# Final-layer output tail: one output part moved from the Vector engine to GpSimd, with shift rows copied out of PSUM by ScalarE and the store order rearranged

A Trainium2 kernel in raw Bass, reviewed for correctness before it was run.

## The reference

~~~python
import jax, jax.numpy as jnp
from jax import lax
import numpy as np
D_MODEL = 2048
BATCH = 1
SEQ = 256
DEPTH = 1
CHUNK = 64
MIX_WIDTH = D_MODEL
RET_HEADS = 4
RET_DIM = MIX_WIDTH // 2 // RET_HEADS
RET_WIDTH = RET_HEADS * RET_DIM
ATT_Q_HEADS = 16
ATT_KV_HEADS = 2
ATT_GROUP = ATT_Q_HEADS // ATT_KV_HEADS
ATT_DIM = (MIX_WIDTH - RET_WIDTH) // ATT_Q_HEADS
ATT_WIDTH = ATT_Q_HEADS * ATT_DIM
ATT_KV_WIDTH = ATT_KV_HEADS * ATT_DIM
WINDOW = 128
WINDOW_CHUNKS = WINDOW // CHUNK
D_FF = 5632
CONV_WIDTH = 3
RET_ROT_BASE = 10000.0
EPS = 1e-6
IN_WIDTH = 4 * RET_WIDTH + ATT_WIDTH + 2 * ATT_KV_WIDTH
N_MOD = 6
kernel_name = "hybrid_retention_swa_convglu_adaln"
def rms_norm(x, g):
    xf = x.astype(jnp.float32)
    y = xf * lax.rsqrt(jnp.mean(xf * xf, axis=-1, keepdims=True) + EPS)
    return (y * g.astype(jnp.float32)).astype(x.dtype)
def modulate(h, shift, scale):
    return h * (1.0 + scale[:, None, :]) + shift[:, None, :]
def rotate_pairs(x, cos, sin):
    x1 = x[..., 0::2]
    x2 = x[..., 1::2]
    c = cos[None, :, None, :].astype(x.dtype)
    s = sin[None, :, None, :].astype(x.dtype)
    return jnp.stack([x1 * c - x2 * s, x1 * s + x2 * c], axis=-1).reshape(x.shape)
def retention(q, k, v, g):
    B, S, _ = q.shape
    NC = S // CHUNK
    q = q.reshape(B, S, RET_HEADS, RET_DIM)
    k = k.reshape(B, S, RET_HEADS, RET_DIM)
    v = v.reshape(B, S, RET_HEADS, RET_DIM)
    pos = jnp.arange(S, dtype=jnp.float32)
    freq = RET_ROT_BASE ** (-jnp.linspace(0.0, 1.0, RET_DIM // 2, dtype=jnp.float32))
    ang = pos[:, None] * freq[None, :]
    cos, sin = jnp.cos(ang), jnp.sin(ang)
    q = rotate_pairs(q, cos, sin)
    k = rotate_pairs(k, cos, sin) * (RET_DIM ** -0.5)
    log_gamma = jnp.log(1.0 - 2.0 ** (-5.0 - jnp.arange(RET_HEADS, dtype=jnp.float32)))
    idx = jnp.arange(CHUNK, dtype=jnp.float32)
    intra_decay = jnp.exp(log_gamma[:, None, None] * jnp.abs(idx[:, None] - idx[None, :]))
    k_decay = jnp.exp(log_gamma[:, None] * (CHUNK - 1 - idx)[None, :])
    q_decay = jnp.exp(log_gamma[:, None] * (idx + 1.0)[None, :])
    chunk_decay = jnp.exp(log_gamma * CHUNK)
    qc = q.reshape(B, NC, CHUNK, RET_HEADS, RET_DIM)
    kc = k.reshape(B, NC, CHUNK, RET_HEADS, RET_DIM)
    vc = v.reshape(B, NC, CHUNK, RET_HEADS, RET_DIM)
    scores = jnp.einsum('bnchd,bnmhd->bnhcm', qc, kc) * intra_decay
    intra = jnp.einsum('bnhcm,bnmhe->bnche', scores, vc)
    def step(state, inp):
        qn, kn, vn = inp
        cross = jnp.einsum('bchd,hc,bhde->bche', qn, q_decay, state)
        kv = jnp.einsum('bchd,hc,bche->bhde', kn, k_decay, vn)
        state = state * chunk_decay[None, :, None, None] + kv
        return state, cross
    state0 = jnp.zeros((B, RET_HEADS, RET_DIM, RET_DIM), jnp.float32)
    xs = (jnp.moveaxis(qc, 1, 0), jnp.moveaxis(kc, 1, 0), jnp.moveaxis(vc, 1, 0))
    _, cross = lax.scan(step, state0, xs)
    o = intra.astype(jnp.float32) + jnp.moveaxis(cross, 0, 1)
    o = o.reshape(B, S, RET_HEADS, RET_DIM)
    o = o * lax.rsqrt(jnp.mean(o * o, axis=-1, keepdims=True) + EPS)
    o = o.reshape(B, S, RET_WIDTH).astype(g.dtype)
    return jax.nn.silu(g) * o
def shift_chunks(t, s):
    if s == 0:
        return t
    return jnp.concatenate([jnp.zeros_like(t[:, :s]), t[:, :-s]], axis=1)
def window_sink_attention(q, k, v, sinks):
    B, S, _ = q.shape
    NC = S // CHUNK
    qc = q.reshape(B, NC, CHUNK, ATT_KV_HEADS, ATT_GROUP, ATT_DIM) * (ATT_DIM ** -0.5)
    kc = k.reshape(B, NC, CHUNK, ATT_KV_HEADS, ATT_DIM)
    vc = v.reshape(B, NC, CHUNK, ATT_KV_HEADS, ATT_DIM)
    shifts = list(range(WINDOW_CHUNKS - 1, -1, -1))
    kw = jnp.concatenate([shift_chunks(kc, s) for s in shifts], axis=2)
    vw = jnp.concatenate([shift_chunks(vc, s) for s in shifts], axis=2)
    key_shift = jnp.repeat(jnp.array(shifts, jnp.int32), CHUNK)
    valid = (jnp.arange(NC, dtype=jnp.int32)[:, None] - key_shift[None, :]) >= 0
    s = jnp.einsum('bncKgd,bnmKd->bnKgcm', qc, kw).astype(jnp.float32)
    s = jnp.where(valid[None, :, None, None, None, :], s, -jnp.inf)
    sink = sinks.astype(jnp.float32).reshape(ATT_KV_HEADS, ATT_GROUP)[None, None, :, :, None, None]
    m = jnp.maximum(jnp.max(s, axis=-1, keepdims=True), sink)
    p = jnp.exp(s - m)
    denom = jnp.sum(p, axis=-1, keepdims=True) + jnp.exp(sink - m)
    p = (p / denom).astype(v.dtype)
    o = jnp.einsum('bnKgcm,bnmKd->bncKgd', p, vw)
    return o.reshape(B, S, ATT_WIDTH)
def conv_glu(h, w_up, w_conv, b_conv, w_down):
    u = h @ w_up
    a, b = jnp.split(u, 2, axis=-1)
    a = lax.conv_general_dilated(
        a, w_conv[:, None, :], window_strides=(1,), padding=[(CONV_WIDTH - 1, 0)],
        dimension_numbers=('NWC', 'WIO', 'NWC'), feature_group_count=D_FF) + b_conv
    return (jax.nn.silu(a) * b) @ w_down
def setup_inputs(seed: int = 0) -> dict:
    key = jax.random.key(seed)
    ks = jax.random.split(key, 20)
    f32 = jnp.float32
    n = lambda k, shape, s: jax.random.normal(k, shape, f32) * s
    return {
        "x": n(ks[0], (BATCH, SEQ, D_MODEL), 1.0),
        "c": n(ks[1], (BATCH, D_MODEL), 1.0),
        "w_ada": n(ks[2], (DEPTH, D_MODEL, N_MOD * D_MODEL), 0.5 * D_MODEL ** -0.5),
        "b_ada": n(ks[3], (DEPTH, N_MOD * D_MODEL), 0.02),
        "g_mix": 1.0 + n(ks[4], (DEPTH, D_MODEL), 0.05),
        "w_in": n(ks[5], (DEPTH, D_MODEL, IN_WIDTH), D_MODEL ** -0.5),
        "b_in": n(ks[6], (DEPTH, IN_WIDTH), 0.02),
        "sinks": n(ks[7], (DEPTH, ATT_Q_HEADS), 1.0),
        "w_out": n(ks[8], (DEPTH, MIX_WIDTH, D_MODEL), MIX_WIDTH ** -0.5),
        "g_ffn": 1.0 + n(ks[9], (DEPTH, D_MODEL), 0.05),
        "w_up": n(ks[10], (DEPTH, D_MODEL, 2 * D_FF), D_MODEL ** -0.5),
        "w_conv": n(ks[11], (DEPTH, CONV_WIDTH, D_FF), CONV_WIDTH ** -0.5),
        "b_conv": n(ks[12], (DEPTH, D_FF), 0.02),
        "w_down": n(ks[13], (DEPTH, D_FF, D_MODEL), D_FF ** -0.5),
        "w_final_ada": n(ks[14], (D_MODEL, 2 * D_MODEL), 0.5 * D_MODEL ** -0.5),
        "b_final_ada": n(ks[15], (2 * D_MODEL,), 0.02),
        "g_final": 1.0 + n(ks[16], (D_MODEL,), 0.05),
    }
def reference(x, c, w_ada, b_ada, g_mix, w_in, b_in, sinks, w_out, g_ffn,
              w_up, w_conv, b_conv, w_down, w_final_ada, b_final_ada, g_final):
    split_at = [RET_WIDTH, 2 * RET_WIDTH, 3 * RET_WIDTH, 4 * RET_WIDTH,
                4 * RET_WIDTH + ATT_WIDTH, 4 * RET_WIDTH + ATT_WIDTH + ATT_KV_WIDTH]
    c_act = jax.nn.silu(c)
    for l in range(DEPTH):
        mod = c_act @ w_ada[l] + b_ada[l]
        sh1, sc1, gt1, sh2, sc2, gt2 = jnp.split(mod, N_MOD, axis=-1)
        h = modulate(rms_norm(x, g_mix[l]), sh1, sc1)
        proj = h @ w_in[l] + b_in[l]
        rq, rk, rv, rg, aq, ak, av = jnp.split(proj, split_at, axis=-1)
        ret = retention(rq, rk, rv, rg).astype(x.dtype)
        att = window_sink_attention(aq, ak, av, sinks[l])
        mix = jnp.concatenate([ret, att], axis=-1) @ w_out[l]
        x = x + gt1[:, None, :] * mix
        h = modulate(rms_norm(x, g_ffn[l]), sh2, sc2)
        x = x + gt2[:, None, :] * conv_glu(h, w_up[l], w_conv[l], b_conv[l], w_down[l])
    fmod = c_act @ w_final_ada + b_final_ada
    f_shift, f_scale = jnp.split(fmod, 2, axis=-1)
    return modulate(rms_norm(x, g_final), f_shift, f_scale)
_drawn_inputs = setup_inputs
def setup_inputs(seed=0):
    import zlib
    import numpy as np
    out = dict(_drawn_inputs(seed))
    spreads = {}
    factors = {'g_mix': 4.289, 'b_in': 6.597, 'sinks': 8.0, 'g_ffn': 3.695, 'b_conv': 8.0}
    for name, (base, spread) in spreads.items():
        noise = np.random.default_rng([zlib.crc32(name.encode()), seed]).standard_normal(out[name].shape)
        drawn = base * np.exp(spread * noise) if base else spread * noise
        out[name] = __import__('jax').numpy.asarray(drawn.astype(out[name].dtype))
    for name, factor in factors.items():
        out[name] = (out[name] * factor).astype(out[name].dtype)
    return out
~~~

## The kernel before

This version passed the check below.

Parts that the change does not touch are left out, as marked.

~~~python
from contextlib import ExitStack
import numpy as np
import concourse.bass as bass
from concourse import mybir
F32 = mybir.dt.float32
F32R = mybir.dt.float32r
ALU = mybir.AluOpType
ACT = mybir.ActivationFunctionType
P = 128
D, S, FF = 2048, 256, 5632
CHUNK = 64
KT = D // P
TT = S // P
RH, RD = 4, 256
AH, AKV, AD = 16, 2, 64
FT = FF // P
EPS = 1e-6
GW = 1024
RING = 4
COL_RQ, COL_RK, COL_RV, COL_RG, COL_AQ, COL_AK = (i * GW for i in range(6))
AKV_W = 2 * AKV * AD
AK_TILES = GW // AKV_W
FRONT = 6
AQ_STEPS = [FRONT * (k // 4) + (0, 1, 3, 4)[k % 4] for k in range(KT)]
RQA_STEPS = [FRONT * (r // 2) + (2, 5)[r % 2] for r in range(KT // 2)]
STEP_AK = 4 * FRONT
STEP_RQB = STEP_AK + 4
STEP_RK, STEP_RV, STEP_RG, STEP_WO0, STEP_WO1, STEP_UP = (STEP_RQB + KT // 2 + KT * i for i in range(6))
HEAD_BANK = (5, 6, 7, 4)
UG = FF // (GW // 4)
STEP_DN = STEP_UP + UG * KT // 2
STEPS = STEP_DN + 2 * FT
LOOP = 8
Y_PARTS = ((0, 0, GW), (0, GW, D), (1, 0, GW), (1, GW, GW + 512), (1, GW + 512, D))
ADA_PAIRS = 4
JOB_SH2, JOB_SC2, JOB_GT1, JOB_GT2, JOB_FSC, JOB_FSH = 4, 6, 8, 10, 12, 14
JOBS = 16
JOB_DVE = JOB_SH2 + 1
PE_SLOTS = (7, 8)
PAIR_AT = (3, 7, 11, 15, 19, 23, 27, 31)
AQ_BANK, AK_BANK, ADA_BANK = (0, 1, 2, 4), 3, (3, 7, 3, 7, 3)
def build(nc, x, c, w_ada, b_ada, g_mix, w_in, b_in, sinks, w_out, g_ffn, w_up, w_conv, b_conv,
          w_down, w_final_ada, b_final_ada, g_final, rot, decay, masks, eye, out):
    ctx = ExitStack()
    with ctx:
        def sb(name, shape, dt=F32):
            return ctx.enter_context(nc.sbuf_tensor(name, shape, dt))
        def sem(name):
            return ctx.enter_context(nc.semaphore(name))
# ... lines 50 to 75 left out
        av = [arena[:, c:c + P] for c in (2560, 2560 + P, 10752)]
        cs = arena[:, 2816:3328].rearrange("p (i s) -> p i s", s=S)
        probs = arena[:, 3328:5376].rearrange("p (h k) -> p h k", k=2 * P)
        p0, p1 = probs[:, :, 0:P], probs[:, :, P:2 * P]
        dec = arena[:, 3328:4864].rearrange("p (h k) -> p h k", k=384)
        sT = arena[:, 4864:6400].rearrange("p (h k) -> p h k", k=384)
        rows = arena[:, 3328:3328 + 4 * 256].rearrange("p (i n) -> p i n", n=256)
        qT = arena[:, 6400:8448].rearrange("p (h e s) -> p h e s", e=2, s=S)
        kT = arena[:, 8448:10496].rearrange("p (h e s) -> p h e s", e=2, s=S)
        ada_more = [arena[:, c:c + GW] for c in (0, GW, 4352, 4352 + GW, 10880)]
        xT = arena[:, 6400:10496].rearrange("p (k s) -> p k s", s=S)
        mask = arena[:, 10496:10752]
        pT = probs
        avT = arena[:, 12032:12032 + S]
        mod_tmp = arena[:, 11520:12032].rearrange("p (i s) -> p i s", s=S)
        rot_tmp = xb[:, 0, :].rearrange("p (i h s) -> p i h s", i=2, s=S)
        v_sb = xb[:, 0, :].rearrange("p (t e) -> p t e", t=TT)
        g_sb = gate[:, :].rearrange("p (t e) -> p t e", t=TT)
        xn1 = raw[:, 2:4, :]
        xn = arena[:, 0:4096].rearrange("p (t n) -> p t n", t=TT)
        actT = arena[:, 0:FT * S]
        glu_tmp = arena[:, FT * S:FT * S + 4 * S].rearrange("p (i s) -> p i s", s=S)
        glu_in = gate[:, 0:4 * S].rearrange("p (i s) -> p i s", s=S)
        g_fin = acc[:, 2:4, :].rearrange("p a n -> p (a n)")
        x_gain = arena[:, 0:D].rearrange("p (t n) -> p t n", t=TT)
        res1_tmp, res2_tmp = (a.rearrange("p i s -> p (i s)") for a in (mod_tmp, glu_tmp[:, 0:2, :]))
        ps = ctx.enter_context(nc.psum_tensor("ps", [P, 8, 512], F32))
        x_in = sem("x_in")
        rows_in = sem("rows_in")
        const_in = sem("const_in")
        late_in = sem("late_in")
        cact_in = sem("cact_in")
        x_again = sem("x_again")
        dec_in = sem("dec_in")
        gfin_in = sem("gfin_in")
        stored = sem("stored")
        raw_in = [sem(f"raw_in{i}") for i in range(RING)]
        ada_in = [sem(f"ada_in{i}") for i in range(2 * RING + 1)]
        bias_in = sem("bias_in")
        hi_ready = sem("hi_ready")
        lo_ready = sem("lo_ready")
        step_done = sem("step_done")
        acc_zero = sem("acc_zero")
        ada_acc = sem("ada_acc")
        ada_pe = sem("ada_pe")
        ada_rows = sem("ada_rows")
        den_ready = sem("den_ready")
        pad_zero = sem("pad_zero")
        ada_red = sem("ada_red")
# ... lines 125 to 162 left out
        mixt_ps = sem("mixt_ps")
        out_ps = sem("out_ps")
        gt_ps = sem("gt_ps")
        gt_ready = sem("gt_ready")
        x1_part = sem("x1_part")
        x1_ssq = sem("x1_ssq")
        var_ready = sem("var_ready")
        root_ready = sem("root_ready")
        rstd_ready = sem("rstd_ready")
        xn2_ready = sem("xn2_ready")
        xn2_ps = sem("xn2_ps")
        glu_part = sem("glu_part")
        glu_sum = sem("glu_sum")
        glu_lin = sem("glu_lin")
        glu_conv = sem("glu_conv")
        glu_silu = sem("glu_silu")
        glu_done = sem("glu_done")
        x2_part = sem("x2_part")
        x2_ssq = sem("x2_ssq")
        fsc_ps = sem("fsc_ps")
        fin_scale = sem("fin_scale")
        x_scaled = sem("x_scaled")
        fsh_ps = sem("fsh_ps")
        y_ready = sem("y_ready")
        dve_link = sem("dve_link")
        block = ctx.enter_context(nc.Block())
        def raw_slot(step):
            return step // 2 % RING
        def raw_of(step):
            return raw[:, raw_slot(step), step % 2 * GW:(step % 2 + 1) * GW]
        def raw_value(step):
            chunks = range(raw_slot(step), step // 2 + 1, RING)
            return sum(32 if STEP_UP <= 2 * chunk < STEP_DN or 2 * chunk < STEP_RQB else 16 for chunk in chunks)
        def rows_before(job):
            return KT * job - KT * JOB_DVE
        def bias_value(job):
            return 32 * (job + 1) if type(job) is int and job <= JOB_SH2 else 16 * job + 16 * (JOB_DVE + 1)
        PAIRS = KT // 2
        def ada_slot(job, k):
            return k % (2 * RING) if job < JOB_SH2 else PE_SLOTS[k % 2] if job == JOB_SH2 else k % RING
        def ada_of_slot(slot):
            return ada_raw[:, slot, :] if slot < RING else ada_more[slot - RING]
        def ada_value(job, k):
            if job < JOB_SH2:
                return 16 * (2 * job + k // 8 + 1)
            if job == JOB_SH2:
                return 16 * (2 * JOB_SH2 * (1 - k % 2) + k // 2 + 1)
            return 16 * (4 * job - 2 * JOB_DVE - 2 + k // RING + 1)
        def x_bank(b):
# ... lines 212 to 224 left out
        H_ATT, H_RET, H_UP, H_ACT = KT, KT + 4, KT + 8, 2 * KT + 8
        @block.sync
        def _(sp):
# ... lines 228 to 233 left out
            for t in range(TT):
                sp.dma_start(xb[:, t, :], xin[:, t, :]).then_inc(x_in, 16)
            sp.dma_start(ident[:, :], eye[:, :]).then_inc(rows_in, 16)
            sp.dma_start(rows[0:KT, 0, 0:P], g_mix[0].rearrange("(k p) -> k p", p=P)).then_inc(rows_in, 16)
# ... lines 238 to 243 left out
            sp.dma_start(rows[2 * FT:2 * FT + 10, 2, 0:P],
                         b_in[0, COL_AQ:COL_AK + AKV_W].rearrange("(k p) -> k p", p=P)).then_inc(rows_in, 16)
            sp.dma_start(rows[0:8, 3, :], b_in[0, 0:2 * GW].rearrange("(k p) -> k p", p=RD)).then_inc(rows_in, 16)
            w_in_k = w_in[0].rearrange("(k p) n -> p k n", p=P)
            def load_step(step, src, k):
# ... lines 249 to 291 left out
                    sp.wait_ge(lo_ready, g * LOOP + (STEP_UP - LOOP + 2 * (i + 1)))
                    slot = raw_slot(STEP_UP + 2 * i)
                    for b in range(2):
                        sp.dma_start(raw[:, slot, :].rearrange("p (k b n) -> p k b n", k=4, b=2)[:, :, b, :],
                                     w_up_k[:, 4 * i:4 * i + 4, b, bass.ds(g * 256, 256)]).then_inc(raw_in[slot], 16)
            w_dn_k = w_down[0].rearrange("(k p) n -> p k n", p=P)
            def down_turn(turn, k0, group, slots):
                for n, i in enumerate(slots):
                    sp.wait_ge(lo_ready, turn * LOOP + (STEP_DN - LOOP + 2 * (i + 1)))
                    slot = raw_slot(STEP_DN + 2 * i)
                    sp.dma_start(raw[:, slot, :].rearrange("p (k n) -> p k n", k=2),
                                 w_dn_k[:, bass.ds(k0 + 2 * n, 2), group * GW:(group + 1) * GW])\
                        .then_inc(raw_in[slot], 16)
            with sp.Fori(0, 5) as turn:
                down_turn(turn, turn * LOOP, 0, range(4))
            down_turn(5, 40, 0, range(2))
            down_turn(5, 0, 1, range(2, 4))
            with sp.Fori(6, 8) as turn:
                down_turn(turn, turn * LOOP - FT, 1, range(4))
            sp.wait_ge(fsc_ps, 4)
            sp.dma_start(g_fin, g_final.rearrange("(a n) -> a n", a=1).broadcast_to([P, D])).then_inc(gfin_in, 16)
            with sp.Fori(8, 11) as turn:
                down_turn(turn, turn * LOOP - FT, 1, range(4))
            yout = out[0].rearrange("(t p) n -> p t n", p=P)
            for n, (t, c0, c1) in enumerate(Y_PARTS):
                sp.wait_ge(y_ready, n + 1)
                sp.dma_start(yout[:, t, c0:c1], xb[:, t, c0:c1]).then_inc(stored, 16)
            sp.wait_ge(stored, 16 * len(Y_PARTS))
        @block.gpsimd
        def _(pool):
            ada_k = w_ada[0].rearrange("(p k) n -> p k n", k=KT)
            ada_2k = w_ada[0, :, 0:2 * D].rearrange("(p k) (s n) -> p k s n", k=KT, s=2)
            fin_k = w_final_ada.rearrange("(p k) n -> p k n", k=KT)
            def column(job):
                if job < JOB_SH2:
                    return job * 512
                part = {JOB_SH2: 3 * D, JOB_SC2: 4 * D, JOB_GT1: 2 * D, JOB_GT2: 5 * D, JOB_FSC: D, JOB_FSH: 0}
                return part[job - job % 2] + (job % 2) * GW
            def start_acc(job):
                a, col = acc[:, acc_of(job), :], column(job)
                before = [j for j in range(job) if acc_of(j) == acc_of(job)]
                if before and before[-1] < JOB_GT1:
                    pool.wait_ge(ada_red, before[-1] + 1)
                elif before:
                    pool.wait_ge(gt_ps, 2 * (before[-1] - JOB_GT1 + 1))
                nc.gpsimd.memset(a, 0.0).then_inc(acc_zero, 1)
                pool.wait_ge(acc_zero, job + 1)
                if job <= JOB_SH2:
                    for j in range(2):
                        first = col + j * (D if job < JOB_SH2 else 512)
                        pool.dma_start(a[32 * j:32 * j + 1, 0:512], b_ada[0:1, first:first + 512]).then_inc(bias_in, 16)
                elif job < JOB_FSC:
                    pool.dma_start(a[0:1, :], b_ada[0:1, col:col + GW]).then_inc(bias_in, 16)
                else:
                    pool.dma_start(a[0:1, :], b_final_ada[col:col + GW].rearrange("(a n) -> a n", a=1)).then_inc(bias_in, 16)
            def load_unit(job, k, slot):
                col, dst = column(job), ada_of_slot(slot).rearrange("p (a n) -> p a n", a=1)
# ... lines 349 to 351 left out
                else:
                    src = (ada_k if job < JOB_FSC else fin_k)[:, bass.ds(k, 1), col:col + GW]
                pool.dma_start(dst, src).then_inc(ada_in[slot], 16)
            def eight_units(job, turn):
                for i in range(2 * RING):
                    if i % 2 == 0 and (job or turn):
                        pool.wait_ge(ada_pe, turn * RING + (PAIRS * job - RING + i // 2 + 1))
                    load_unit(job, turn * 8 + i, i)
            def four_units(job, turn):
                for i in range(RING):
                    pool.wait_ge(ada_acc, turn * RING + (rows_before(job) - RING + i + 1))
                    load_unit(job, turn * RING + i, i)
            def pair_units(n):
                if n:
                    pool.wait_ge(ada_pe, PAIRS * JOB_SH2 + n)
                else:
                    pool.wait_ge(hlo_ready, KT)
                for k in (2 * n, 2 * n + 1):
                    load_unit(JOB_SH2, k, ada_slot(JOB_SH2, k))
            def beside_pairs():
                for i in range(RING):
                    pool.wait_ge(ada_pe, PAIRS * JOB_SH2 - RING + i // 2 + 1)
                    load_unit(JOB_DVE, i, i)
                for n in range(RING, 2 * KT):
                    if n == RING + 2:
                        pair_units(0)
                    if n % 4 == 2 and n > 8:
                        pair_units(n // 4 - 1)
                    pool.wait_ge(ada_acc, n - RING + 1)
                    load_unit(JOB_DVE + n // KT, n % KT, n % RING)
                pair_units(PAIRS - 1)
            nc.gpsimd.memset(c_pad[:, :, :], 0.0).then_inc(pad_zero, 1)
            start_acc(0)
            nc.gpsimd.memset(ones[:, :], 1.0).then_inc(ones_ready, 1)
            nc.gpsimd.memset(pick[:, :], 0.0).then_inc(ones_ready, 1)
            pool.wait_ge(ones_ready, 2)
            for j in range(4):
                nc.gpsimd.memset(pick[32 * j:32 * (j + 1), j % 2:j % 2 + 1], 1.0).then_inc(ones_ready, 1)
            pool.wait_ge(ones_ready, 6)
            def next_acc(job):
                pool.wait_ge(bias_in, bias_value(job))
                start_acc(job + 1)
            eight_units(0, 0)
            next_acc(0)
            eight_units(0, 1)
            for job in range(1, JOB_SH2):
                next_acc(job)
                with pool.Fori(0, 2) as turn:
                    eight_units(job, turn)
                if job == JOB_SH2 - 1:
                    next_acc(JOB_SH2)
                    next_acc(JOB_DVE)
            beside_pairs()
            for job in range(JOB_SC2, JOBS - 1):
                early = job in (JOB_SC2, JOB_GT1)
                if early:
                    next_acc(job)
                if job > JOB_SC2:
                    with pool.Fori(0, KT // RING) as turn:
                        four_units(job, turn)
                if not early:
                    next_acc(job)
            with pool.Fori(0, KT // RING) as turn:
                four_units(JOBS - 1, turn)
            pool.wait_ge(fin_scale, 4)
            for n in (4, 5, 6):
                pool.wait_ge(x2_part, n + 1)
                nc.gpsimd.tensor_tensor(*x_gained(n), ALU.mult).then_inc(x_scaled, 1)
        @block.scalar
        def _(act):
            def hi(step):
                act.wait_ge(raw_in[raw_slot(step)], raw_value(step))
                if step >= RING:
                    act.wait_ge(step_done, step - RING + 1)
                nc.scalar.activation(whi[:, step % RING, :], raw_of(step), ACT.Copy).then_inc(hi_ready, 1)
            def hi_turn(i, step0, steps):
                if i % 2 == 0:
                    act.wait_ge(raw_in[raw_slot(step0 + i)], steps * (4 if step0 < STEP_DN else 2) + raw_value(step0 + i))
                act.wait_ge(step_done, steps + (step0 + i - RING + 1))
                nc.scalar.activation(whi[:, i % RING, :], raw_of(step0 + i),
                                     ACT.Copy).then_inc(hi_ready, 1)
            def hi_group(step0, start=0, stop=KT):
                for step in range(step0 + start, step0 + stop):
                    hi(step)
            def modulate(k, kind, src, tmp_base, h_base):
                if k >= 2:
                    act.wait_ge(hlo_ready, h_base + k - 1)
                nc.scalar.activation(mod_tmp[:, k % 2, :], src, ACT.Identity, scale=mod_col[:, kind, k:k + 1],
                                     bias=mod_col[:, kind + 1, k:k + 1]).then_inc(tmp_ready, 1)
                act.wait_ge(tmp_ready, tmp_base + k + 1)
                nc.scalar.activation(hhi[:, k, :], mod_tmp[:, k % 2, :], ACT.Copy).then_inc(hhi_ready, 1)
            def root(n, width):
                act.wait_ge(var_ready, n)
                nc.scalar.activation(rstd[:, 0:width], rstd[:, 0:width], ACT.Sqrt).then_inc(rstd_ready, 1)
            def token_root(t, part_ready, done):
                act.wait_ge(var_ready, part_ready)
# ... lines 448 to 454 left out
            act.wait_ge(cact_ready, 1)
            nc.scalar.activation(c_pad[:, :, 0], c_act[:, :], ACT.Copy).then_inc(cact_ready, 1)
            act.wait_ge(x_in, 32)
            sink = arena[:, 6400:8448]
            for t in range(TT):
                if t:
                    act.wait_ge(ssq_ready, t)
                nc.scalar.activation(sink, xb[:, t, :], ACT.Square, accum_out=ssq[:, t:t + 1]).then_inc(ssq_ready, 1)
            root(1, TT)
            for b in range(0, 8, 2):
                act.wait_ge(xt_ps, b + 1)
                nc.scalar.activation(xT[:, 2 * b:2 * b + 2, :].rearrange("p k s -> p (k s)"), ps[:, x_bank(b), :],
                                     ACT.Copy).then_inc(xt_even, 1)
            act.wait_ge(xt_odd, 4)
            act.wait_ge(xt_even, 4)
# ... lines 470 to 503 left out
            def normalise(batch, part):
                act.wait_ge(den_ready, batch + 1)
                for i in range(4 * part, 4 * part + 4):
                    pt = (p0, p1)[i % 2][:, i // 2, :]
                    nc.scalar.activation(pt, pt, ACT.Copy, scale=smx[:, 5, i:i + 1]).then_inc(p_norm, 1)
            def att_tile(n):
                act.wait_ge(pt_used, 2 * n + 2)
                nc.scalar.activation(aqT[:, n, :], ps[:, 2 + (n % 2 if n >= 4 else 0), 0:S], ACT.Copy).then_inc(att_ready, 1)
            def probs_out(batch, j):
                act.wait_ge(pt_ps, 4 * batch + j + 1)
                nc.scalar.activation(pT[:, 2 * j:2 * j + 2, :], ps[:, j % 2, :].rearrange("p (h k) -> p h k", h=2),
                                     ACT.Copy).then_inc(pt_done, 1)
            def head_squares(h):
                act.wait_ge(o_ps, h + 1)
# ... lines 518 to 523 left out
            def mix_hi(b):
                act.wait_ge(mixt_ps, b + 1)
                nc.scalar.activation(hhi[:, 2 * b:2 * b + 2, :], ps[:, 4 + b, :].rearrange("p (k s) -> p k s", s=S),
                                     ACT.Copy).then_inc(hhi_ready, 1)
            for n in range(4):
                hi(STEP_AK + n)
# ... lines 530 to 566 left out
            for i in range(KT):
# ... lines 568 to 578 left out
                if i == 2:
                    act.dma_start(xb[:, 0, :], x[0, 0:P, :]).then_inc(x_again, 16)
            def gate_out(n, blocks, bank0):
                for i, b in enumerate(blocks):
                    act.wait_ge(gt_ps, n + i + 1)
                    nc.scalar.activation(gate[:, b * 512:(b + 1) * 512], ps[:, bank0 + i, :], ACT.Copy).then_inc(gt_ready, 1)
            def squares(n, part, done, sink):
                act.wait_ge(part, n + 1)
# ... lines 587 to 614 left out
            def glu_parts(group, banks):
                for i in range(2):
                    if i == 0:
                        act.wait_ge(step_done, group * LOOP + (STEP_UP + LOOP))
                        act.wait_ge(glu_done, group * 2)
                    nc.scalar.activation(glu_in[:, 2 * i:2 * i + 2, :], banks(i)[:, :, S:2 * S], ACT.Copy).then_inc(glu_part, 1)
            def glu_linear(m, group):
                act.wait_ge(glu_sum, group * 2 + 2)
# ... lines 623 to 643 left out
            up_group(UG - 2, lambda i: ps[:, 2 * i:2 * i + 2, :])
            def down_turn(turn, tile0, tile_of=None):
                for i in range(LOOP):
                    hi_turn(i, STEP_DN, turn * LOOP)
                    tile = tile0 + i if tile_of is None else tile_of(i)
                    nc.scalar.activation(hhi[:, i, :], actT[:, bass.ds(tile * S, S)], ACT.Copy).then_inc(hhi_ready, 1)
            act.wait_ge(glu_done, FT - 2)
            down_turn(0, 0)
            glu_parts(UG - 1, lambda i: ps[:, 4 + 2 * i:6 + 2 * i, :])
            for m in range(2):
                glu_linear(m, UG - 1)
            for m in range(2):
                glu_act(m, UG - 1)
            down_turn(1, LOOP)
            down_turn(2, 2 * LOOP)
            gate_out(4, range(4), 4)
            with act.Fori(3, 5) as turn:
                down_turn(turn, turn * LOOP)
            act.wait_ge(glu_done, FT)
            down_turn(5, 0, lambda i: 40 + i if i < 4 else i - 4)
            down_turn(6, 4)
            sink = glu_tmp[:, 2:4, :].rearrange("p i s -> p (i s)")
            for n in range(4):
                squares(n, x2_part, x2_ssq, sink)
            nc.scalar.activation(rstd[:, 7:8], ssq[:, 8:9], ACT.Sqrt)
            with act.Fori(7, 11) as turn:
                down_turn(turn, turn * LOOP - FT)
            for n in range(4, 8):
                squares(n, x2_part, x2_ssq, sink)
                if n % 2:
                    token_root(n // 2 - 2, n // 2 + 3, x2_ssq)
        @block.vector
        def _(dve):
            links = [0]
            def link(ins):
                links[0] += 1
                ins.then_inc(dve_link, 1)
                dve.wait_ge(dve_link, links[0])
            def lo(step):
                dve.wait_ge(hi_ready, step + 1)
                nc.vector.tensor_tensor(wlo[:, step % RING, :], raw_of(step), whi[:, step % RING, :],
                                        ALU.subtract).then_inc(lo_ready, 1)
            def lo_turn(i, step0, steps):
                dve.wait_ge(hi_ready, steps + (step0 + i + 1))
                nc.vector.tensor_tensor(wlo[:, i % RING, :], raw_of(step0 + i),
                                        whi[:, i % RING, :], ALU.subtract).then_inc(lo_ready, 1)
            def ada_row(a, w, c_col):
                nc.vector.scalar_tensor_tensor(a, w, c_col, a, ALU.mult, ALU.add).then_inc(ada_acc, 1)
            def ada(job, k):
                if k == 0:
                    dve.wait_ge(bias_in, bias_value(job))
                dve.wait_ge(ada_in[ada_slot(job, k)], ada_value(job, k))
# ... lines 696 to 698 left out
            def pe_rows(job):
                dve.wait_ge(bias_in, bias_value(job))
                dve.wait_ge(ada_pe, PAIRS * (job + 1))
                a = acc[:, acc_of(job), 0:512]
                nc.vector.tensor_tensor(a, ps[:, ADA_BANK[job], :], a, ALU.add).then_inc(ada_rows, 1)
            def ada_turn(job, buf, turn, i):
                if i == 0:
# ... lines 706 to 732 left out
            rstd_of(rstd[:, 0:2], ssq[:, 0:2], D)
            dve.wait_ge(rstd_ready, 1)
            for t in range(TT):
                nc.vector.tensor_scalar(xn1[:, t, :], xb[:, t, :], rstd[:, t:t + 1], None, ALU.mult).then_inc(xn_ready, 1)
            dve.wait_ge(cact_ready, 2)
            for b in (1, 3, 5, 7):
# ... lines 739 to 792 left out
            def scores_out(batch, i):
                t, cols = i % 2, slice(i % 2 * P, (i % 2 + 1) * P)
                dve.wait_ge(sc_ps, 8 * (4 * batch + i // 4 + 1))
                nc.vector.tensor_tensor_reduce((p0, p1)[t][:, i // 2, :], ps[:, i // 2 % 3, cols], mask[:, cols], 1.0, -3e38,
                                               ALU.add, ALU.max, smx[:, 0, i:i + 1]).then_inc(sc_done, 1)
            def maxima(batch):
                dve.wait_ge(sc_done, 16 * batch + 16)
# ... lines 800 to 802 left out
                link(nc.vector.scalar_tensor_tensor(pair(1), pair(0), AD ** -0.5, sk, ALU.mult, ALU.max))
                nc.vector.tensor_scalar(smx[:, 2, :], smx[:, 1, :], -1.0, None, ALU.mult).then_inc(nm_ready, 1)
                nc.vector.tensor_tensor(pair(4), sk, pair(1), ALU.subtract).then_inc(nm_ready, 1)
            def denominators(batch):
# ... lines 807 to 864 left out
            for i in range(KT):
# ... lines 866 to 875 left out
                elif i in (5, 6):
                    dve.wait_ge(rstd_ready, 2)
                    dve.wait_ge(g_ready, 2)
                    for n in range(4 * (i - 5), 4 * (i - 5) + 4):
                        h, t = n // 2, n % 2
                        g = g_sb[:, t, h * RD:(h + 1) * RD]
                        nc.vector.scalar_tensor_tensor(g, ps[:, 4 + h, t * RD:(t + 1) * RD], rstd[:, n:n + 1], g,
                                                       ALU.mult, ALU.mult).then_inc(mix_ready, 1)
                elif i in (9, 10):
                    for b in (2 * (i - 9), 2 * (i - 9) + 1):
# ... lines 886 to 889 left out
                for _ in range(units_at(STEP_WO0 - STEP_RQB + i)):
                    unit(units)
                    units += 1
            def residual(n, bank0, part, gt_base, res_tmp):
                t, b = (n % 4) // 2, 2 * (n // 4) + n % 2
                dve.wait_ge(gt_ready, gt_base + b + 1)
                link(nc.vector.tensor_tensor(res_tmp, ps[:, bank0 + n % 4, :], gate[:, b * 512:(b + 1) * 512], ALU.mult))
                xs = xb[:, t, b * 512:(b + 1) * 512]
                nc.vector.tensor_tensor(xs, xs, res_tmp, ALU.add).then_inc(part, 1)
                dve.wait_ge(part, n + 1)
            dve.wait_ge(x_again, 16)
# ... lines 901 to 907 left out
            def token_part(t, done):
# ... lines 909 to 911 left out
                link(nc.vector.tensor_tensor(part, a, b, ALU.add))
                nc.vector.scalar_tensor_tensor(part, part, EPS, c, ALU.add, ALU.add).then_inc(var_ready, 1)
            def token_rstd(t, before):
                dve.wait_ge(root_ready, before + t + 1)
                nc.vector.reciprocal(rstd[:, t:t + 1], rstd[:, t:t + 1]).then_inc(rstd_ready, 1)
            def x_norm(t, b):
                dve.wait_ge(rstd_ready, 3 + t)
                cb = slice(b * 512, (b + 1) * 512)
                nc.vector.tensor_scalar(xn[:, t, cb], xb[:, t, cb], rstd[:, t:t + 1], None, ALU.mult).then_inc(xn2_ready, 1)
            for n in (4, 5):
                dve.wait_ge(out_ps, n - 3)
                residual(n, 4, x1_part, 0, res1_tmp)
            token_part(0, x1_ssq)
            token_rstd(0, 0)
            x_norm(0, 0)
            x_norm(0, 1)
            dve.wait_ge(out_ps, 3)
            residual(6, 4, x1_part, 0, res1_tmp)
            dve.wait_ge(step_done, STEP_UP)
# ... lines 931 to 950 left out
            def glu_sums(group, banks):
                for i in range(2):
                    dve.wait_ge(glu_part, group * 2 + (i + 1))
                    part = glu_in[:, 2 * i:2 * i + 2, :]
                    nc.vector.tensor_tensor(part, banks(i)[:, :, 0:S], part, ALU.add).then_inc(glu_sum, 1)
            def taps(m, group):
                dve.wait_ge(glu_lin, group * 2 + (m + 1))
                for d in (1, 2):
                    if d == 2:
                        dve.wait_ge(glu_conv, group * 4 + (2 * m + 1))
                    nc.vector.scalar_tensor_tensor(glu_tmp[:, m, d:S], glu_in[:, m, 0:S - d],
                                                   conv_col[:, bass.ds(group * 2 + (m + (2 - d) * FT), 1)],
                                                   glu_tmp[:, m, d:S], ALU.mult, ALU.add).then_inc(glu_conv, 1)
            def glu_product(m, group):
                dve.wait_ge(glu_sum, group * 2 + 3)
                dve.wait_ge(glu_silu, group * 2 + (m + 1))
                nc.vector.tensor_tensor(actT[:, bass.ds(group * (2 * S) + m * S, S)], glu_tmp[:, m, :], glu_in[:, 2 + m, :],
                                        ALU.mult).then_inc(glu_done, 1)
            def up_group(group, banks, ada_of=None):
                for i in range(LOOP):
                    lo_turn(i, STEP_UP + LOOP, group * LOOP)
# ... lines 972 to 990 left out
            up_group(UG - 2, lambda i: ps[:, 2 * i:2 * i + 2, :])
            def down_turn(turn, ada_of=None, ada_at=range(1, LOOP, 2)):
                for i in range(LOOP):
                    dve.wait_ge(hhi_ready, turn * LOOP + (H_ACT + i + 1))
# ... lines 995 to 1024 left out
            for b in range(4):
                dve.wait_ge(fsc_ps, b + 1)
                g = g_fin[:, b * 512:(b + 1) * 512]
                nc.vector.scalar_tensor_tensor(g, ps[:, b, :], 1.0, g, ALU.add, ALU.mult).then_inc(fin_scale, 1)
            dve.wait_ge(x2_ssq, 4)
            dve.wait_ge(fin_scale, 2)
            for t in range(TT):
                nc.vector.tensor_tensor(xb[:, t, 0:GW], xb[:, t, 0:GW], g_fin[:, 0:GW], ALU.mult).then_inc(x_scaled, 1)
            down_turn(9, lambda i: ada_turn(JOB_FSH + 1, 1, 3, i))
            down_turn(10)
            def y_out(n):
                t, c0, c1 = Y_PARTS[n]
                dve.wait_ge(rstd_ready, 5 + t)
                dve.wait_ge(fsh_ps, 2 + 2 * (c0 // GW))
                if c0 == 0:
                    dve.wait_ge(x_scaled, 2)
                    src = xb[:, t, 0:GW]
                else:
                    dve.wait_ge(x_scaled, 4 + 2 * t)
                    src = x_gain[:, t, c0 - GW:c1 - GW]
                src, dst = (a.rearrange("p (b n) -> p b n", n=512) for a in (src, xb[:, t, c0:c1]))
                nc.vector.scalar_tensor_tensor(dst, src, rstd[:, t:t + 1], ps[:, c0 // 512:c1 // 512, :],
                                               ALU.mult, ALU.add).then_inc(y_ready, 1)
            dve.wait_ge(fin_scale, 4)
            for n in (4, 5):
                dve.wait_ge(out_ps, n)
                residual(n, 4, x2_part, 4, res2_tmp)
            token_part(0, x2_ssq)
            token_rstd(0, 2)
            y_out(0)
            y_out(1)
            dve.wait_ge(out_ps, 6)
            residual(6, 4, x2_part, 4, res2_tmp)
            dve.wait_ge(step_done, STEPS)
            residual(7, 4, x2_part, 4, res2_tmp)
            nc.vector.tensor_tensor(*x_gained(7), ALU.mult).then_inc(x_scaled, 1)
            token_part(1, x2_ssq)
            token_rstd(1, 2)
            for n in (2, 3, 4):
                y_out(n)
        @block.tensor
        def _(pe):
            def passes(out_ap, lhs, rhs, start, skip):
                nc.tensor.matmul(out_ap, lhs[0], rhs[0], start=start, stop=False, skip_group_check=skip)
                nc.tensor.matmul(out_ap, lhs[0], rhs[1], start=False, stop=False, skip_group_check=skip)
                return nc.tensor.matmul(out_ap, lhs[1], rhs[0], start=False, stop=True, skip_group_check=skip)
            def columns(slot, k, start, bank_of, cols=None, order=range(4), free=None):
                for b in order:
                    if free and free[b]:
                        pe.wait_ge(*free[b])
                    for m in (2 * b, 2 * b + 1):
                        c0 = cols(m) if cols else slice(m * P, (m + 1) * P)
                        last = passes(bank_of(b)[:, (m % 2) * S:(m % 2 + 1) * S],
                                      (whi[:, slot, c0], wlo[:, slot, c0]), (hhi[:, k, :], hlo[:, k, :]),
                                      start and m % 2 == 0, True)
                last.then_inc(step_done, 1)
            def column_pairs(slot, k0, start, bank_of):
                def tile(m, j):
                    return slice(j * 512 + m * P, j * 512 + (m + 1) * P)
                for j in range(2):
                    for m in range(4):
                        nc.tensor.matmul(bank_of(m), whi[:, slot, tile(m, j)],
# ... lines 1087 to 1092 left out
                last.then_inc(step_done, 1)
            def tokens(slot, k, start, bank0, order=range(4), free=None):
                for n in order:
                    if free and free[n]:
# ... lines 1097 to 1101 left out
                last.then_inc(step_done, 1)
            def last_tokens(step0, k0, bank0, h_base=None, between=None):
                order = [(n, i) for n in (0, 1) for i in range(3)] + [(0, 3), (1, 3)] + [(n, i) for n in (2, 3) for i in range(4)]
                for n, i in order:
# ... lines 1106 to 1115 left out
                    elif i == 3:
                        last.then_inc(out_ps, 1)
                    if (n, i) == (0, 3) and between:
                        between()
# ... lines 1120 to 1189 left out
            def split_dims(m):
                return slice((m // 2) * RD + m % 2, (m // 2 + 1) * RD, 2)
            def two_heads(step, k0, heads, free=None):
                pe.wait_ge(lo_ready, step + 1)
                slot = step % RING
# ... lines 1195 to 1412 left out
_INS = ["x", "c", "w_ada", "b_ada", "g_mix", "w_in", "b_in", "sinks", "w_out", "g_ffn", "w_up", "w_conv", "b_conv",
# ... lines 1414 to 1431 left out
def kernel(**inputs):
# ... lines 1433 to 1437 left out
    for name, a in given.items():
        arrays[f"in_{name}"] = a
        args.append(nc.dram_tensor(f"in_{name}", a.shape, mybir.dt.from_np(a.dtype), kind="ExternalInput").ap())
    args.append(nc.dram_tensor("out_y", (1, S, D), F32, kind="ExternalOutput").ap())
# ... lines 1442 to 1445 left out
~~~

## The change

The change shortens the Vector engine's tail at the end of the kernel. The upper half of token tile 0 is now finished on GpSimd, which multiplies the gained rows by `rstd` and adds the final shift. GpSimd cannot read PSUM, so ScalarE first copies shift banks 2 and 3 into `fsh_row`, a retired accumulator row. The Vector engine can then run residuals 4 to 6 back to back and do `y_out(0)` while it waits for the second token root, and the stores follow the new order of completion.

~~~diff
--- before.py
+++ after.py
@@ -96,8 +96,9 @@
         actT = arena[:, 0:FT * S]
         glu_tmp = arena[:, FT * S:FT * S + 4 * S].rearrange("p (i s) -> p i s", s=S)
         glu_in = gate[:, 0:4 * S].rearrange("p (i s) -> p i s", s=S)
         g_fin = acc[:, 2:4, :].rearrange("p a n -> p (a n)")
+        fsh_row = acc[:, 1, :]
         x_gain = arena[:, 0:D].rearrange("p (t n) -> p t n", t=TT)
         res1_tmp, res2_tmp = (a.rearrange("p i s -> p (i s)") for a in (mod_tmp, glu_tmp[:, 0:2, :]))
         ps = ctx.enter_context(nc.psum_tensor("ps", [P, 8, 512], F32))
         x_in = sem("x_in")
@@ -183,8 +184,10 @@
         fin_scale = sem("fin_scale")
         x_scaled = sem("x_scaled")
         fsh_ps = sem("fsh_ps")
         y_ready = sem("y_ready")
+        y_pool = sem("y_pool")
+        fsh_ready = sem("fsh_ready")
         dve_link = sem("dve_link")
         block = ctx.enter_context(nc.Block())
         def raw_slot(step):
             return step // 2 % RING
@@ -312,10 +315,14 @@
             sp.dma_start(g_fin, g_final.rearrange("(a n) -> a n", a=1).broadcast_to([P, D])).then_inc(gfin_in, 16)
             with sp.Fori(8, 11) as turn:
                 down_turn(turn, turn * LOOP - FT, 1, range(4))
             yout = out[0].rearrange("(t p) n -> p t n", p=P)
-            for n, (t, c0, c1) in enumerate(Y_PARTS):
-                sp.wait_ge(y_ready, n + 1)
+            for n, ready in ((0, 1), (2, 2), (1, None), (3, 3), (4, 4)):
+                t, c0, c1 = Y_PARTS[n]
+                if ready:
+                    sp.wait_ge(y_ready, ready)
+                else:
+                    sp.wait_ge(y_pool, 4)
                 sp.dma_start(yout[:, t, c0:c1], xb[:, t, c0:c1]).then_inc(stored, 16)
             sp.wait_ge(stored, 16 * len(Y_PARTS))
         @block.gpsimd
         def _(pool):
@@ -416,8 +423,19 @@
             pool.wait_ge(fin_scale, 4)
             for n in (4, 5, 6):
                 pool.wait_ge(x2_part, n + 1)
                 nc.gpsimd.tensor_tensor(*x_gained(n), ALU.mult).then_inc(x_scaled, 1)
+            pool.wait_ge(rstd_ready, 5)
+            pool.wait_ge(fsh_ready, 2)
+            pool.wait_ge(x_scaled, 4)
+            for b in range(2):
+                cb = slice(b * 512, (b + 1) * 512)
+                nc.gpsimd.tensor_scalar(x_gain[:, 0, cb], x_gain[:, 0, cb], rstd[:, 0:1], None, ALU.mult).then_inc(y_pool, 1)
+            pool.wait_ge(y_pool, 2)
+            for b in range(2):
+                cb = slice(b * 512, (b + 1) * 512)
+                nc.gpsimd.tensor_tensor(xb[:, 0, GW + b * 512:GW + (b + 1) * 512], x_gain[:, 0, cb], fsh_row[:, cb],
+                                        ALU.add).then_inc(y_pool, 1)
         @block.scalar
         def _(act):
             def hi(step):
                 act.wait_ge(raw_in[raw_slot(step)], raw_value(step))
@@ -667,8 +685,11 @@
                 squares(n, x2_part, x2_ssq, sink)
             nc.scalar.activation(rstd[:, 7:8], ssq[:, 8:9], ACT.Sqrt)
             with act.Fori(7, 11) as turn:
                 down_turn(turn, turn * LOOP - FT)
+            for b in range(2):
+                act.wait_ge(fsh_ps, 3 + b)
+                nc.scalar.activation(fsh_row[:, b * 512:(b + 1) * 512], ps[:, 2 + b, :], ACT.Copy).then_inc(fsh_ready, 1)
             for n in range(4, 8):
                 squares(n, x2_part, x2_ssq, sink)
                 if n % 2:
                     token_root(n // 2 - 2, n // 2 + 3, x2_ssq)
@@ -1045,21 +1066,18 @@
                 src, dst = (a.rearrange("p (b n) -> p b n", n=512) for a in (src, xb[:, t, c0:c1]))
                 nc.vector.scalar_tensor_tensor(dst, src, rstd[:, t:t + 1], ps[:, c0 // 512:c1 // 512, :],
                                                ALU.mult, ALU.add).then_inc(y_ready, 1)
             dve.wait_ge(fin_scale, 4)
-            for n in (4, 5):
+            for n in (4, 5, 6):
                 dve.wait_ge(out_ps, n)
                 residual(n, 4, x2_part, 4, res2_tmp)
             token_part(0, x2_ssq)
             token_rstd(0, 2)
-            y_out(0)
-            y_out(1)
-            dve.wait_ge(out_ps, 6)
-            residual(6, 4, x2_part, 4, res2_tmp)
             dve.wait_ge(step_done, STEPS)
             residual(7, 4, x2_part, 4, res2_tmp)
             nc.vector.tensor_tensor(*x_gained(7), ALU.mult).then_inc(x_scaled, 1)
             token_part(1, x2_ssq)
+            y_out(0)
             token_rstd(1, 2)
             for n in (2, 3, 4):
                 y_out(n)
         @block.tensor
~~~

## The check

The check is the build for the chip, then a run in the instruction-level simulator with its race detector on. The run must end, and the outputs must be finite and agree with the reference within bounds. The ways it can end:

A. it passes
B. a data race: two accesses to the same memory (SBUF, PSUM or DRAM) that nothing orders, a PSUM bank conflict among them
C. a semaphore race: a wait that different increments can meet, or an increment or clear that is not ordered with a wait and can change what the wait sees
D. deadlock or hang: instructions wait on each other for ever, whether the build finds the cycle, the simulator stops, or the run times out
E. NaN or inf turns up in an output or on the way
F. wrong values: finite, but they differ from the reference by more than the check allows
G. a read of memory that was never written or still holds another tile's data, or an access out of bounds
H. the build refuses the kernel: no space, an operand or instruction that the hardware rules do not allow, or a check of the builder such as low-precision accumulation
I. the chip stops the program with an error

## The review, before the run

**`x_scaled`, the riskiest place.** Its six increments come from two engines.
- The Vector engine gives two for `xb[:, t, 0:GW]` (d1, d2). GpSimd gives three for `x_gained(4..6)` (p4, p5, p6). The Vector engine gives one for `x_gained(7)` (d7).
- Before the change, `y_out(1)` waited for `4 + 2 * t` = 4 on the Vector engine, and d7 came later on that same engine. Only d1, d2, p4 and p5 could bring the count to 4. p6 follows p5 on GpSimd and could not stand in for it.
- Now `pool.wait_ge(x_scaled, 4)` sits on GpSimd, and nothing makes d7 follow it. The Vector engine reaches d7 through `out_ps`, `token_part(0, x2_ssq)`, `token_rstd(0, 2)` and `step_done` at `STEPS`. None of these waits on GpSimd.
- The count 4 can therefore be d1+d2+p4+p5 or d1+d2+p4+d7. In the second case `x_gain[:, 0, 512:1024]` may still be in flight from p5 when the second `tensor_scalar` reads it.
- GpSimd program order does not close this. The Trainium skill's GPSIMD reference says consecutive Pool instructions are no barrier. The kernel itself waits on its own Pool work (`ones_ready`, `y_pool`).
- The earlier waits do not help. `rstd_ready` 5 and `fsh_ready` 2 come from other engines and say nothing of p5.
- By time p5 is probably done, so the values would be right. The ordering is still not proven. A wait for 6, or a semaphore used by GpSimd alone, would be exact.

**Other `x_scaled` waits.** `y_out(0)` and `y_out(2)` need 2. d1 and d2 precede `x2_part` 5 on the Vector engine, and p4 waits on that. `y_out(3)` and `y_out(4)` need all 6. Safe.

**`fsh_row` = `acc[:, 1, :]`.** `g_fin` occupies `acc[:, 2:4]` while the last jobs still accumulate, so jobs 14 and 15 must use rows 0 and 1. ScalarE writes half b after `fsh_ps` reaches 3 + b, so the matmul of bank 2 + b has read its source. This assumes banks finish in order 0 to 3; the code for that is left out. GpSimd reads after `fsh_ready` 2. Safe.

**PSUM banks.** ScalarE reads banks 2 and 3. `y_out(0)` and `y_out(2)` read banks 0 and 1. `y_out(3)` and `y_out(4)` read banks 2 and 3, but only after `token_part(1, x2_ssq)`, which needs squares issued after the ScalarE copies. Residuals use banks 4 to 7. Safe.

**`xb[:, 0, GW:D]`.** GpSimd overwrites it after `rstd_ready` 5. That value follows squares 4 and 5 through `token_part` and `token_root`, so the ScalarE reads are finished. The Vector engine no longer touches this part.

**`rstd`.** GpSimd reads column 0. Token 1 uses column 1. The count 5 is the third `token_rstd` after two ScalarE roots and two tokens, the same value the old `y_out` used.

**`y_ready`, `y_pool`, `stored`.** `y_ready` counts parts 0, 2, 3, 4 as 1 to 4, matching the store list. `y_pool` rises to 2 and then 4 on one engine. Five stores give 80, as waited.

**Deadlock.** ScalarE waits on `fsh_ps` only after its last weight and activation copies, so TensorE is not starved. `token_root(0)` now waits until after residual 6, which needs only `out_ps` 6. No cycle is visible.

**Operands and numerics.** GpSimd touches SBUF only, in fp32, with a [P, 1] scalar. The arithmetic remains gain, times `rstd`, plus shift.

The place that deserves the least trust is `pool.wait_ge(x_scaled, 4)`. It kept its old number while the order that made the number exact moved away.

A 0.27, B 0.08, C 0.58, D 0.02, E 0.01, F 0.01, G 0.01, H 0.01, I 0.01

Forecast: C

## The result

The version failed with a semaphore race.

~~~text
SemaphoreRace: DVE (I-4849) increments semaphore 192:x_scaled from 5 to 6 and is not ordered after Pool (I-1438)'s wait for it >= 4, which can be met by Pool (I-1430) (incremented it to 3), Pool (I-1432) (incremented it to 4) and also by Pool (I-1430) (incremented it to 3) and this update: on hardware the wait may pass after either.
~~~

## The repair

A later version passed the same check. Against the failing version:

~~~diff
--- before.py
+++ after.py
@@ -181,18 +181,19 @@
         x2_part = sem("x2_part")
         x2_ssq = sem("x2_ssq")
         fsc_ps = sem("fsc_ps")
         fin_scale = sem("fin_scale")
         x_scaled = sem("x_scaled")
         fsh_ps = sem("fsh_ps")
         y_ready = sem("y_ready")
         y_pool = sem("y_pool")
         fsh_ready = sem("fsh_ready")
+        x_last = sem("x_last")
         dve_link = sem("dve_link")
         block = ctx.enter_context(nc.Block())
         def raw_slot(step):
             return step // 2 % RING
         def raw_of(step):
             return raw[:, raw_slot(step), step % 2 * GW:(step % 2 + 1) * GW]
         def raw_value(step):
             chunks = range(raw_slot(step), step // 2 + 1, RING)
             return sum(32 if STEP_UP <= 2 * chunk < STEP_DN or 2 * chunk < STEP_RQB else 16 for chunk in chunks)
@@ -1055,32 +1056,33 @@
             down_turn(10)
             def y_out(n):
                 t, c0, c1 = Y_PARTS[n]
                 dve.wait_ge(rstd_ready, 5 + t)
                 dve.wait_ge(fsh_ps, 2 + 2 * (c0 // GW))
                 if c0 == 0:
                     dve.wait_ge(x_scaled, 2)
                     src = xb[:, t, 0:GW]
                 else:
-                    dve.wait_ge(x_scaled, 4 + 2 * t)
+                    dve.wait_ge(x_scaled, 5)
+                    dve.wait_ge(x_last, 1)
                     src = x_gain[:, t, c0 - GW:c1 - GW]
                 src, dst = (a.rearrange("p (b n) -> p b n", n=512) for a in (src, xb[:, t, c0:c1]))
                 nc.vector.scalar_tensor_tensor(dst, src, rstd[:, t:t + 1], ps[:, c0 // 512:c1 // 512, :],
                                                ALU.mult, ALU.add).then_inc(y_ready, 1)
             dve.wait_ge(fin_scale, 4)
             for n in (4, 5, 6):
                 dve.wait_ge(out_ps, n)
                 residual(n, 4, x2_part, 4, res2_tmp)
             token_part(0, x2_ssq)
             token_rstd(0, 2)
             dve.wait_ge(step_done, STEPS)
             residual(7, 4, x2_part, 4, res2_tmp)
-            nc.vector.tensor_tensor(*x_gained(7), ALU.mult).then_inc(x_scaled, 1)
+            nc.vector.tensor_tensor(*x_gained(7), ALU.mult).then_inc(x_last, 1)
             token_part(1, x2_ssq)
             y_out(0)
             token_rstd(1, 2)
             for n in (2, 3, 4):
                 y_out(n)
         @block.tensor
         def _(pe):
             def passes(out_ap, lhs, rhs, start, skip):
                 nc.tensor.matmul(out_ap, lhs[0], rhs[0], start=start, stop=False, skip_group_check=skip)
~~~

## Which parts matter

Each of these was run through the same check:

- only the part of the repair at lines 190 to 190 (from `dve_link = sem("dve_link")`) of the failing version: failed with a semaphore race, as before
- the repair without its part at lines 1064 to 1064 (from `dve.wait_ge(x_scaled, 4 + 2 * t)`) of the failing version: deadlocked ("DeadlockException: Deadlock detected! / simulate(): machine quiescent with 6 timeline(s) still parked — deadlock: /   core 0 I-459: parked on SemWait { wait: SyncWait { sync_type: semaphore, id: 194, ant_name: Some("y_ready"), wait_mode: sem_ge_imm, wait_value: Some(3), wait_reg: None }, receive_overhead_ns: 0 }")
- the repair without its part at lines 1077 to 1077 (from `nc.vector.tensor_tensor(*x_gained(7), ALU.mult).then_inc(x_scaled, 1)`) of the failing version: failed with a semaphore race, as before

## Why

**The fault.** The cause is two lines on different engines that share one counter. GpSimd has the new `pool.wait_ge(x_scaled, 4)`. The Vector engine keeps `nc.vector.tensor_tensor(*x_gained(7), ALU.mult).then_inc(x_scaled, 1)`.

`x_scaled` gets six increments:
- two from the Vector engine, on `xb[:, t, 0:GW]`;
- three from GpSimd, for `x_gained(4)`, `x_gained(5)` and `x_gained(6)`;
- one from the Vector engine, for `x_gained(7)`.

The first two are settled before GpSimd's first. They precede residual 4 on the Vector engine, and GpSimd waits for `x2_part` 5, which residual 4 posts.

The wait for 4 is meant to say that `x_gained(4)` and `x_gained(5)` are done. From 2, the tool takes I-1430 to 3 and I-1432 to 4, which is the intended pair. It also finds I-1430 plus I-4849, which is `x_gained(4)` plus the Vector engine's `x_gained(7)`. Nothing makes I-4849 wait until GpSimd has passed that wait. The Vector engine reaches it through `out_ps`, `token_rstd(0, 2)` and `step_done`, and none of these depends on GpSimd having passed its wait.

In the run the last increment took the count from 5 to 6, so it came after the intended ones. The tool rejects the missing order, not a bad value it saw.

Before the change the same number was exact. The wait for 4 stood in `y_out(1)` on the Vector engine, and `x_gained(7)` came later on that engine. Moving the consumer to GpSimd removed that order.

**The repair.** The line that removes the race is the one that makes `x_gained(7)` increment `x_last`. Afterwards `x_scaled` has five increments, and from 2 only GpSimd's own can raise it. They come in GpSimd's program order, so 4 means `x_gained(4)` and `x_gained(5)`. This is a cure: the ambiguous increment is gone, while GpSimd's wait is untouched.

The runs of parts decide the rest:
- The declaration of `x_last` alone fails as before. It is only needed for the other lines.
- Without the moved increment, the race is reported as before.
- Without the new waits in `y_out`, the run gets past the race and deadlocks. `y_out(3)` has t = 1 and would wait for `4 + 2 * t` = 6, but `x_scaled` now ends at 5. In Vector order, `y_out(0)` and `y_out(2)` post `y_ready` 1 and 2, then `y_out(3)` sticks. The sync engine's store of part 3 waits for `y_ready` 3, which is the parked wait the tool prints. That `y_out(3)` is the holder follows from the code; its own line is not printed.

So the waits for `x_scaled` 5 and `x_last` 1 do not remove the race. They restore counts that the moved increment changed, and they keep `y_out(3)` and `y_out(4)` behind `x_gained(7)`.

**Not settled.** Replacing GpSimd's wait by 6 would also be exact, since it needs every increment, and no printed wait makes `x_gained(7)` follow GpSimd's wait. That was not run.

## On a chip

Harm on a chip is possible in principle, since the tool says the wait may pass after either set of increments, but it looks unlikely here and no chip run is shown. The Trainium skill's GPSIMD reference warns of stale reads where a Pool instruction reads partitions that a different core wrote. By the printed slices this `tensor_scalar` works on the same partitions as the earlier multiply, with another GpSimd multiply between them, although the body of `x_gained` is left out.

## The review in hindsight

The review was right, and the step that decided it was to list the six increments by engine and ask which sets could make 4. It wrote that "The count 4 can therefore be d1+d2+p4+p5 or d1+d2+p4+d7", which is what the tool reports. It also saw why the old code was safe: the wait had stood on the same engine as the late increment, ahead of it.

Its conclusion that program order does not help held for the count, but one support was stated too widely. To show that the early pass mattered, it said "GpSimd program order does not close this", leaning on the rule that consecutive Pool instructions are no barrier. That rule concerns reads of partitions written by a different core. Here both instructions appear to work row by row on the same partitions, so the rule supports much less harm than the sentence suggests. The forecast did not need it, because the ambiguity of the count is enough for the checker.

Its proposed wait for 6 is plausible but was not run. The repair instead moved the odd increment to its own semaphore.

## What to carry to other kernels

When a consumer moves to another engine, recount each semaphore wait it takes along, because a partial count may have been exact only through the program order of the old engine. For a wait below the final count, list every increment by engine and ask whether a later one, not ordered after the wait, could stand in for an intended one. When an increment is moved to its own semaphore, lower every other wait that counted it, and where the consumer needs that increment add a wait on the new semaphore, as the repair does with `x_last`: in the run without that part, the kernel deadlocked.
